# A change to a kernel

A Trainium2 kernel in raw Bass. Each change is traced through the code before it is run; then its result is given, and at the end why.

## The inputs

From the reference program:

~~~python
D_MODEL = 1024
BATCH = 1
SEQ = 256
DEPTH = 1
CHUNK = 64
Q_BLOCK = 128
MEM_LEN = 256
MEM_HEADS = 4
MEM_DIM = D_MODEL // MEM_HEADS
FOX_DIM = 64
FOX_W = D_MODEL // 4
FOX_HEADS = FOX_W // FOX_DIM
DIFF_QK_DIM = 32
DIFF_V_DIM = 2 * DIFF_QK_DIM
DIFF_W = D_MODEL // 4
DIFF_HEADS = DIFF_W // DIFF_V_DIM
HGRN_DIM = 128
HGRN_W = D_MODEL - FOX_W - DIFF_W
HGRN_HEADS = HGRN_W // HGRN_DIM
MIX_W = FOX_W + DIFF_W + HGRN_W
IN_SIZES = (FOX_W, FOX_W, FOX_W, FOX_HEADS, DIFF_W, DIFF_W, DIFF_W, HGRN_W, HGRN_W, HGRN_W, HGRN_W)
IN_W = sum(IN_SIZES)
N_EXPERTS = 16
N_GROUPS = 4
EXPERTS_PER_GROUP = N_EXPERTS // N_GROUPS
TOP_K = 2
EXPERT_FF = D_MODEL // 2
ALPHA = (2 * DEPTH) ** 0.25
BETA = (8 * DEPTH) ** -0.25
LN_EPS = 1e-5
DEPTH_2 = 2
HEAD_DIM = 64
N_SLOTS = D_MODEL // HEAD_DIM
A_HEADS = 8
A_LATENT = 128
IDX_HEADS = 8
IDX_DIM = 64
A_TOPK_MAX = 256
B_HEADS = 8
B_KV_HEADS = 2
B_WINDOW = 128
C_HEADS = 16
C_KV_HEADS = 2
CMP_BLOCK = 32
CMP_STRIDE = 16
SLC_BLOCK = 64
def setup_inputs(seed=0):
    out = dict(first_inputs(seed))
    for name, value in second_inputs(seed + 1).items():
        if name != "x":
            out[name + "_2"] = value
    return out
def setup_inputs(seed=0):
    import zlib
    import numpy as np
    out = dict(_drawn_inputs(seed))
    spreads = {}
    factors = {'lam_k2': 8.0,
     'diff_norm_g': 2.829,
     'hgrn_norm_g': 3.123,
     'ev_ckv_gain_2': 8.0,
     'ev_sinks_2': 64.0,
     'od_pe_k_2': 27.071,
     'od_pe_v_2': 4.287}
    for name, (base, spread) in spreads.items():
        noise = np.random.default_rng([zlib.crc32(name.encode()), seed]).standard_normal(out[name].shape)
        drawn = base * np.exp(spread * noise) if base else spread * noise
        out[name] = jnp.asarray(drawn.astype(out[name].dtype))
    for name, factor in factors.items():
        out[name] = (out[name] * factor).astype(out[name].dtype)
    return out
~~~

## The kernel

This version passes the check below. Parts that the changes do not touch are left out, as marked.

~~~python
import math
from contextlib import ExitStack
import numpy as np
import concourse.bass as bass
from concourse import mybir
ALU = mybir.AluOpType
ACT = mybir.ActivationFunctionType
AX = mybir.AxisListType
F32 = mybir.dt.float32
R32 = mybir.dt.float32r
P = 128
T = 256
TT = T // P
D = 1024
KT = D // P
COLS = 256
RING = 6
RAW = 4
SLOT = KT * COLS
# ... lines 20 to 65 left out
    at, off = {}, 0
    for name, a in parts:
        at[name] = (off, a.shape[1])
# ... lines 69 to 86 left out
class Layer:
    def __init__(self, name, names, group, n_exp, ff, split):
        self.name, self.names, self.group, self.split = name, names, group, split
        self.slots, self.units, self.per = SLOTS // group, n_exp // group, ff // WIDE
        self.n = self.units * self.per
        self.rounds = T // self.slots
        self.ring = RING * group
        self.every = list(range(6 * group))
# ... lines 95 to 98 left out
    def nth(self, members, r, n, i, where="in"):
        c = members.index(i) + 1
        if where != "first":
            c -= sum(m >= 4 * self.group for m in members)
        if where == "last":
            c -= sum(m < 4 * self.group for m in members)
        return r * (self.n * len(members)) + n * len(members) + c
    def slot(self, i, where="in"):
        return i - 4 * self.group if where == "last" else i % RING
    def landing(self, r, n, i, where="in"):
# ... lines 109 to 116 left out
    def adds(self, r, u, k):
# ... lines 118 to 126 left out
        self.eng, self.sem, self.n = eng, sem, 0
# ... lines 128 to 132 left out
def two_block_kernel(nc, I, out):
    ctx = ExitStack()
    with ctx:
        def sb(name, shape):
            return ctx.enter_context(nc.sbuf_tensor(name, shape, F32))[tuple(slice(None) for _ in shape)]
        def sb_rounded(name, shape):
            everything = tuple(slice(None) for _ in shape)
            with nc.sbuf_tensor(name + "_rounded", shape, F32) as same:
                rounded = same[everything]
            return sb(name, shape), rounded
        def sem(name):
            return ctx.enter_context(nc.semaphore(name))
        ring, ring_r = sb_rounded("ring", [P, RING, SLOT])
# ... lines 146 to 226 left out
        mem_tok = yT[:].rearrange("p a b -> p (a b)").rearrange("p (a b) -> p a b", a=TT)
# ... lines 228 to 295 left out
        crowded = ctx.enter_context(nc.sbuf_tensor("crowded", [P, 2], mybir.dt.int32))
        g3 = sb("g3", [P, TT, 48])
        F = [ctx.enter_context(nc.psum_tensor(f"psF{i}", [P, 512], F32)) for i in range(4)]
        B = [ctx.enter_context(nc.psum_tensor(f"psB{i}", [P, 512], F32)) for i in range(4)]
        def pair(bank, w=T):
            return bank[:, 0:2 * w].rearrange("p (a b) -> p a b", a=2)
        x_in, mem_in, mem2_in = sem("x_in"), sem("mem_in"), sem("mem2_in")
        eye_in = sem("identity_in")
        weights_high, weights_low = sem("weights_high"), sem("weights_low")
        inputs_high, inputs_low = sem("inputs_high"), sem("inputs_low")
        consts_in, params_in, table_in = sem("consts_in"), sem("params_in"), sem("table_in")
        late_params_in = sem("late_params_in")
# ... lines 308 to 334 left out
        layers = {"moe1": Layer("moe1", ("w1", "w3", "w2"), 2, E1, FF1, False),
                  "moe2": Layer("moe2", ("moe_w_gate_2", "moe_w_up_2", "moe_w_down_2"), 1, E2, FF2, True)}
# ... lines 337 to 343 stand in the diff
        chunks = []
        freed = {}
        landed = [0] * RING
        ready_at = {}
        slot_of, held_before, holder = {}, {}, [None] * RING
        splits, split_no, hi_slot, hi_before = [], {}, {}, {}
# ... lines 350 to 353 left out
        def chunk(src, kt=KT, w=COLS, split=False):
# ... lines 355 to 372 left out
        units = []
        adds = []
        turned_by_halves = []
        def unit(stage, kind, args, dest, func=ACT.Copy, scale=1.0):
# ... lines 377 to 382 left out
        def span(stage):
            n = [i for i, u in enumerate(units) if u[0] == stage]
            return n[0], n[-1] + 1
# ... lines 386 to 395 left out
        def transposes(stage, src, dst, norm=None, rest=None):
# ... lines 397 to 410 left out
        def project(stage, kind, x, src, dest, c0, n, func=ACT.Copy, scale=1.0, plain=0):
# ... lines 412 to 415 left out
        def residual(stage, src, kt=KT):
# ... lines 417 to 476 left out
        def tiles(stage, first, n=4):
# ... lines 478 to 572 left out
        def attention(stage, items):
# ... lines 574 to 584 left out
            while m < len(maps):
                two = maps[m]["v"].shape[2] == 64
# ... lines 587 to 641 left out
        attention("mix3", [([nsa_maps(j)[branch] for branch in range(2) for j in (2 * a, 2 * a + 1)], yT[:, a, :])
                           for a in range(8)])
# ... lines 644 to 659 left out
        def halves_after(no, x):
            end = next(e for e in part_end if x < e)
            got = []
            for c in splits[no:]:
                if c >= end or any(b is not None and b > x for b in (held_before[c], hi_before[c])):
                    break
                got.append(c)
            return got
# ... lines 668 to 681 left out
        G, U, Y, Z = F[0], F[1], B[0:2], [F[2], F[3], B[2], B[3]]
        def experts_loop(fori, layer, unit):
            unit(0, True, False)
            if layer.per == 1:
                for u in range(1, layer.units - 1):
                    unit(u, False, False)
            else:
# ... lines 689 to 697 stand in the diff
                        one_round(again)
                else:
                    with eng.Fori(1, layer.rounds) as again:
                        one_round(again)
# ... lines 702 to 709 stand in the diff
                    sp.wait_ge(*freed[held_before[c]])
                for row, n, at, src in pieces:
                    _, a, w = src.shape
                    sp.dma_start(ring[row:row + n, slot_of[c], at:at + a * w].rearrange("p (a n) -> p a n", a=a),
                                 src).then_inc(w_in[slot_of[c]], 16)
# ... lines 715 to 718 left out
            def load_part(w, e, c, part, slot, landed_):
                kt = KT if part < 2 else 2
# ... lines 721 to 723 left out
            def load_dense(first, steps, before, views):
                def step(c, par, g, peeled):
                    for part, w in enumerate(views):
                        if peeled:
                            sp.wait_ge(*freed[held_before[first + 3 * par + part]])
                        elif part < 2:
                            sp.wait_ge(gu_ready, g * 2 - 2)
                        else:
                            sp.wait_ge(y_ready, g * 4 - 4)
# ... lines 733 to 748 left out
            def load_round(layer, views, r):
# ... lines 750 to 764 left out
                def load(u, s, n, i, where):
# ... lines 766 to 770 left out
                    if where == "last":
                        sp.wait_ge(layer.q["used"], layer.nth(layer.every, r, layer.n - 1, slot))
                    elif not first_use:
                        d, j = layer.before({"first": 0, "second": 1}.get(where), i)
                        prev = "first" if where == "first" or where == "second" and d < 0 else "in"
                        sp.wait_ge(layer.q["used"], layer.nth(layer.every, r, n + d, j, prev))
                    elif isinstance(r, int) and r == 0:
                        sp.wait_ge(*freed[held_before[layer.first + i % RING]])
# ... lines 779 to 796 left out
                if not (isinstance(r, int) and r == 0):
                    sp.wait_ge(layer.q["used"], r * (layer.n * len(layer.every)))
                experts_loop(nc.sync.Fori, layer, unit)
                down(layer.units - 1, layer.per - 1, layer.n, "last")
            def load_routed(layer):
                views = routed_views(layer)
                load_round(layer, views, 0)
                sp.wait_ge(counted, 1 if layer.name == "moe1" else 2)
# ... lines 805 to 811 stand in the diff
            at = RAW
            for name in ("moe1", "dense", "moe2"):
# ... lines 814 to 816 left out
                if name == "dense":
                    _, steps, before = phases["dense"]
# ... lines 819 to 825 left out
            for t in range(TT):
                sp.wait_ge(ln_done, 10 + t)
                sp.dma_start(out[0, P * t:P * t + P, :], h[:, t]).then_inc(out_stored, 16)
            sp.wait_ge(out_stored, 16 * TT)
        @block.gpsimd
        def _(pool):
            pool.wait_ge(w_in[3], 16)
            for cut in (slice(0, EYE.start), slice(EYE.stop, CONST_WIDE.shape[1])):
                pool.dma_start(cw[:, cut], I["const_wide"][:, cut]).then_inc(consts_in, 16)
# ... lines 835 to 906 left out
            first, steps, _ = phases["dense"]
            def low_down(i, par):
                pool.wait_ge(dense_hi_down, i * 2 + (par + 1))
                slot, quarter = 3 * par + 2, SLOT // 4
                for a in range(4):
                    cut = slice(quarter * a, quarter * a + quarter)
# ... lines 913 to 936 left out
        def _(pe):
            mm = nc.tensor.matmul
            def weights(c):
                pe.wait_ge(w_in[slot_of[c]], ready_at[c])
                _, kt, w = chunks[c]
# ... lines 942 to 957 left out
            def split_weights(c):
                pe.wait_ge(weights_low, split_no[c] + 1)
                _, kt, w = chunks[c]
# ... lines 961 to 965 left out
            def emit(u):
                stage, kind, args, dest, _, _ = units[u]
# ... lines 968 to 974 left out
                if kind == "T" and args[1] in split_no and u in behind_norm:
                    whi, wlo = split_weights(args[1])
                    for a in input_pairs[of][1]:
                        for j in range(2):
                            cols = slice(P * j, P * j + P)
                            for k in (2 * a, 2 * a + 1):
                                pair_ready(of, k)
                                first, last_ = k == 2 * input_pairs[of][1][0], k == 2 * input_pairs[of][1][-1] + 1
                                last = product(bank[:, T * j:T * j + T], whi[:, k, cols], wlo[:, k, cols], x_hi_[:, k, :],
                                               x_lo_[:, k, :], first and j == 0, last_, True)
                elif kind == "T" and args[1] in split_no:
                    whi, wlo = split_weights(args[1])
                    for j in range(2):
                        cols = slice(P * j, P * j + P)
# ... lines 989 to 1000 left out
                elif kind == "T":
                    x, c, kt, w, _, _ = args
# ... lines 1003 to 1007 left out
                elif kind == "tok":
                    x, c, kt, w, c0, n = args
# ... lines 1010 to 1016 left out
                elif kind == "dup":
                    x, c, kt, w, c0, groups_ = args
# ... lines 1019 to 1024 left out
                elif kind == "tr":
                    src, j0, _ = args
# ... lines 1027 to 1061 left out
                elif kind == "sumsq":
                    lhs, sq, _ = args
# ... lines 1064 to 1111 left out
            def run(stage):
                for u in range(*span(stage)):
                    emit(u)
# ... lines 1115 to 1117 left out
            def turn_normed(norm):
                u0 = turned_by_halves[norm][1]
                for t in range(TT):
                    pe.wait_ge(normed_half, 3 * norm + t + 1)
                    for u in range(u0, u0 + 4):
# ... lines 1123 to 1126 left out
                        src, j0, _ = units[u][2]
# ... lines 1128 to 1132 left out
            def add(stage, early=0):
                a0, a1 = add_span(stage)
                ks = [2 * pair_ + b for pair_ in input_pairs[stage][1] for b in range(2)]
                def some(a, mine):
                    _, c, _, _ = adds[a]
# ... lines 1138 to 1264 left out
            def expert_steps(name):
                first, steps, before = phases[name]
                def gate_up(i, par, more):
                    for f in range(2):
                        n = 2 * (before + par) + f
                        pe.wait_ge(hid_ready, i * 4 + (n + 1))
                        for part in range(2):
# ... lines 1272 to 1274 left out
                            for k in range(KT):
                                cols = slice(P * f, P * f + P)
# ... lines 1277 to 1281 left out
                def down(i, par):
# ... lines 1283 to 1286 left out
                    for j in range(4):
                        t, c = j // 2, j % 2
                        pe.wait_ge(y_added, i * 8 + (4 * s + j + 1))
                        for f in range(2):
                            n, rows, cols = (2 * s + f) % 4, slice(P * t, P * t + P), slice(512 * c, 512 * c + 512)
                            last = product(B[j][:, :], hid_hi[:, n, rows], hid_lo[:, n, rows], hi[:, f, cols],
                                           lo[:, f, cols], f == 0, f == 1)
                        last.then_inc(y_ready, 1)
                per_step_pair(nc.tensor.Fori, steps, gate_up, down)
                pe.wait_ge(y_added, 4 * (before + steps) + CREDIT)
# ... lines 1297 to 1303 stand in the diff
                    return slice(layer.slots * g, layer.slots * g + layer.slots)
                def chunk(n, i, where):
                    if not layer.split:
                        place = layer.place(n, i)
                        slot = place % layer.ring
                        pe.wait_ge(q["w_in"][slot], (r * layer.n + (place // layer.ring + 1)) * 16)
                        return (raw(slot),)
                    slot = layer.slot(i, where)
                    pe.wait_ge(q["low_dve"], layer.nth(layer.every, r, n, i, where))
# ... lines 1313 to 1316 left out
                def gate_up(n, part, j, where):
                    bank, ws = (G, U)[part], weights_of(n, 2 * part + j, where, 4)
                    for k in range(4):
                        kk, first_, last_ = 4 * j + k, j == 0 and k == 0, j == 1 and k == 3
                        for g in range(group):
# ... lines 1322 to 1324 left out
                            else:
                                ins = mm(bank[rows(g), :], xgT[:, kk, rows(g)], ws[g][0][:, k, :], start=first_, stop=last_)
                            if k == 3:
                                ins.then_inc(q["used"], 1)
                def down(u, s, n, where, next_rows=None):
                    pe.wait_ge(q["turned_dve" if layer.split else "turned_act"], steps_done + n)
                    if s == 0:
                        past(q["y_dve"], 2 * units_done + 2 * u)
                    for j in range(2):
# ... lines 1334 to 1342 stand in the diff
                                        ins = product(Y[c][:, :], hiddenT_hi[:, ff, :], hiddenT_lo[:, ff, :],
                                                      ws[g][0][:, f, cols], ws[g][1][:, f, cols], first_, last_)
                                    else:
                                        ins = mm(Y[c][rows(g), :], hiddenT[:, ff, rows(g)], ws[g][0][:, f, cols],
# ... lines 1347 to 1352 stand in the diff
                        ins = nc.tensor.transpose(Z[0][:, P * f:P * f + P], hidden_tok[:, P * f:P * f + P], eye)
                    ins.then_inc(q["turned"], 1)
                def gather(u, spare):
                    buf = u % 3 if per == 1 else 0
                    pe.wait_ge(q["picked"], units_done + u + 1)
                    if spare is not None:
                        pe.wait_ge(q["added"], spare)
                    halves_h = (h_hi, h_lo_of[layer.name])
                    for a in range(2):
                        cols = slice(512 * a, 512 * a + 512)
# ... lines 1363 to 1367 left out
                def turn_rows(u):
                    rows_ = xg_rows1 if per == 1 else xg_rows2
                    for a in range(2):
                        pe.wait_ge(q["rows_saved"], (units_done + u) * 2 + 2)
                        for k in range(4):
                            kk = 4 * a + k
                            cols = slice(kk, None, KT) if per == 1 else slice(P * kk, P * kk + P)
                            ins = nc.tensor.transpose(Z[2 + a][:, P * k:P * k + P], rows_[:, cols], eye)
                        ins.then_inc(q["slots_ready"], 1)
                def marks(u):
                    buf = u % 3 if per == 1 else 0
                    pe.wait_ge(q["gates"], units_done + u + 1)
                    for t in range(TT):
                        nc.tensor.transpose(Z[1][:, P * t:P * t + P], pick_r[:, buf, t, :], eye)
                    for g in range(group):
                        for t in range(TT):
                            ins = mm(Z[1][rows(g), 2 * P:2 * P + 1], pick_r[:, buf, t, rows(g)],
                                     gate_cols[:, buf, t, g:g + 1], start=(t == 0), stop=(t == TT - 1))
# ... lines 1386 to 1394 stand in the diff
                        mm(bank[:, :], pickT[:, t, :].bitcast(R32), halves_y[layer.name][1][:, c, :].bitcast(R32), start=False, stop=True)\
                            .then_inc(q["scattered"], 1)
# ... lines 1397 to 1399 left out
                def step(u, s, begin, end):
                    n, begins = u * per + s, begin and s == 0
                    where = "first" if begins else "in"
                    if s == 0:
                        xs = 2 if layer.split else 1
                        pe.wait_ge(q["slots_act"], (units_done + u) * xs + xs)
                        pe.wait_ge(q["slots_dve"], (units_done + u) * xs + xs)
# ... lines 1407 to 1410 left out
                    scattered = per == 1 and (isinstance(u, int) and u >= 2) or per > 1 and s == 1 and not begin
                    if not begins:
                        if s == 2:
                            pe.wait_ge(q["added"], layer.adds(r, u, 0))
                        elif per == 1 and (u >= 2 or not (isinstance(r, int) and r == 0)):
                            pe.wait_ge(q["added"], layer.adds(r, u - 2, 0))
# ... lines 1417 to 1423 left out
                    if per == 1 and not begin or per > 1 and s == 1:
                        mine = u if per > 1 else u - 1
                        if scattered:
                            pe.wait_ge(q["added"], layer.adds(r, out_of, 1))
                        marks(mine)
                    if s == per - 1 and not end:
                        gather(u + 1, layer.adds(r, out_of, 3) if scattered else None)
# ... lines 1431 to 1433 left out
                    elif next_rows is not None:
                        turn_rows(next_rows)
                def gate_up_wait(n):
                    past(q["hidden"], steps_done + n)
# ... lines 1438 to 1443 stand in the diff
                turn(layer.n)
                if per == 1:
                    pe.wait_ge(q["turned_act"], steps_done + layer.n)
                    scatter(units_ - 2)
                    pe.wait_ge(q["added"], layer.adds(r, units_ - 2, 1))
                    marks(units_ - 1)
                down(units_ - 1, per - 1, layer.n, "last")
                if per == 1:
                    pe.wait_ge(q["added"], layer.adds(r, units_ - 1, 0))
# ... lines 1453 to 1464 stand in the diff
            pe.wait_ge(table_in, 32)
            pe.wait_ge(set_up, 1)
            run("bias rows")
            pe.wait_ge(params_in, 16 * N_PARAMS)
            run("parameters turned")
# ... lines 1470 to 1487 left out
            pe.wait_ge(proj_saved, saved("mem1 queries"))
# ... lines 1489 to 1576 left out
        def _(act):
# ... lines 1578 to 1586 left out
                request()
                answer(ap_(std, veps, ACT.Sqrt))
            def half_root(t):
# ... lines 1590 to 1597 stand in the diff
                        act.wait_ge(*freed[hi_before[c]])
# ... lines 1599 to 1606 stand in the diff
            def feed_last(stage):
                weight_highs(adds[add_span(stage)[1] - 1][1])
            def save_one(u):
                save_unit(u)
                if chunk_done(u) is not None:
                    weight_highs(chunk_done(u))
            def save(stage, later=0):
                u0, u1 = span(stage)
                for u in range(u0, u1 - later):
# ... lines 1616 to 1627 left out
            def save_unit(u):
                    _, kind, args, dest, func, scale = units[u]
# ... lines 1630 to 1747 left out
            def token_highs(layer):
                ap_(h_hi.bitcast(R32), h[:], ACT.Copy).then_inc(layer.q["tokens_act"], 1)
            def routed_round(layer, r, later=None):
                q, per, units_ = layer.q, layer.per, layer.units
                steps_done, units_done = r * layer.n, r * units_
# ... lines 1753 to 1755 left out
                def high(n, i, where="in"):
                    slot = layer.slot(i, where)
                    act.wait_ge(q["w_in"][slot], layer.landing(r, n, i, where) * 16)
                    ap_(w_hi[slot].bitcast(R32), ring[:, slot], ACT.Copy).then_inc(q["high"], 1)
                def silu(n, where):
                    act.wait_ge(q["used"], layer.nth(layer.every, r, n, 2 * layer.group - 1, where))
                    past(q["hidden"], steps_done + n)
                    ap_(hidden_sg, G[:, :], ACT.Silu).then_inc(q["silu"], 1)
                def turned(n):
                    act.wait_ge(q["turned"], steps_done + n)
                    src = Z[0][:, :].rearrange("p (f s) -> p f s", f=4)
                    ap_(hiddenT_hi.bitcast(R32) if layer.split else hiddenT, src, ACT.Copy).then_inc(q["turned_act"], 1)
                def rows(u):
                    rows_ = xg_rows1 if per == 1 else xg_rows2
                    for a in range(2):
                        act.wait_ge(q["gathered"], (units_done + u) * 2 + (a + 1))
                        ap_(rows_[:, 512 * a:512 * a + 512], Z[2 + a][:, :], ACT.Copy).then_inc(q["rows_saved"], 1)
                def slots(u):
                    for a in range(2 if layer.split else 1):
                        act.wait_ge(q["slots_ready"], (units_done + u) * 2 + (a + 1))
                        src, cut = Z[2 + a][:, :].rearrange("p (k s) -> p k s", k=4), slice(4 * a, 4 * a + 4)
                        ap_(xgT_hi[:, cut].bitcast(R32) if layer.split else xgT[:, cut], src, ACT.Copy)\
# ... lines 1778 to 1785 stand in the diff
                        step(u, s, begin and s == 0, end and s == per - 1, end)
                def step(u, s, begins, ends, end):
# ... lines 1788 to 1791 left out
                    silu(n, where)
                    if not begins:
                        turned(n)
# ... lines 1795 to 1814 left out
                if later is not None:
                    later()
# ... lines 1817 to 1820 left out
                turned(layer.n)
                y_high(units_ - 1, layer.n, "last")
# ... lines 1823 to 1829 stand in the diff
            root()
            save("mem1 values")
            save("bias rows")
            save("parameters turned")
            act.wait_ge(proj_saved, saved("parameters turned"))
            act.wait_ge(params_in, 16 * N_PARAMS)
            save("ln0 transposed")
            forget = span("mix1")[0] + 3
            for u in range(*span("mix1")):
# ... lines 1839 to 1875 left out
            for u in squares:
                ap_(units[u][3], units[u][3], ACT.Exp, scale=-0.5).then_inc(proj_saved, 1)
# ... lines 1878 to 1890 left out
            first_sum(layers["moe1"], ALPHA1)
            token_highs(layers["moe1"])
            save("compressed bias")
            save("count1")
            routed_layer(layers["moe1"])
            save("mem2 transposed")
            first_highs("mem2 keys and values")
            root()
# ... lines 1899 to 1905 stand in the diff
                if i == 0:
                    first, end = span("mix2")
                    save_unit(first)
                    weight_highs(last_chunk("mem2 keys and values"))
                    for u in range(first, end):
                        if u > first:
                            save_unit(u)
                        if chunk_done(u) is not None:
                            weight_highs(chunk_done(u))
# ... lines 1915 to 1981 left out
        def _(dve):
# ... lines 1983 to 1994 left out
            def sums(src, j):
                for t in range(TT):
# ... lines 1997 to 2012 stand in the diff
                        weight_lows(chunk_done(u))
            def last_low(stage):
                weight_lows(adds[add_span(stage)[1] - 1][1])
            def input_pair(stage, i, x, halves_):
                first, order = input_pairs[stage]
                cut = slice(2 * order[i], 2 * order[i] + 2)
                hi_, lo_ = halves_
                V.tensor_copy(hi_[:, cut].bitcast(R32), x[:, cut]).then_inc(inputs_high, 1)
                dve.wait_ge(inputs_high, first + i + 1)
                V.tensor_tensor(lo_[:, cut].bitcast(R32), x[:, cut], hi_[:, cut], ALU.subtract).then_inc(inputs_low, 1)
            def inputs_turned(stage, transposed, x, halves_):
                for i in range(len(input_pairs[stage][1])):
                    dve.wait_ge(proj_saved, span(transposed)[0] + i + 1)
                    input_pair(stage, i, x, halves_)
            def inputs_attended(stage, i, group):
                dve.wait_ge(o_saved, group + 1)
# ... lines 2029 to 2043 left out
            def scale_normed(src, t, cut):
                V.tensor_scalar(h[:, t, cut], src[:, t, cut], mvar[:, t, 0:1], rstd[:, t:t + 1],
                                ALU.subtract, ALU.mult).then_inc(normed_half, 1)
# ... lines 2047 to 2087 left out
            def add(stage, alpha, behind=None):
                a0, a1 = add_span(stage)
                for a in range(a0, a1 - 1):
                    _, c, _, j = adds[a]
                    hs = h[:, :, COLS * j:COLS * j + COLS]
                    dve.wait_ge(res_ready, a + 1)
                    V.scalar_tensor_tensor(out=hs, in0=hs, scalar=alpha, in1=pair(F[a % 4]), op0=ALU.mult,
                                           op1=ALU.add).then_inc(res_added, 1)
                    dve.wait_ge(res_added, a + 1)
# ... lines 2097 to 2102 stand in the diff
                for t in range(TT):
                    if t == 0:
                        dve.wait_ge(res_half, halves_added[0])
                    else:
                        dve.wait_ge(res_ready, a1)
                    ins = V.scalar_tensor_tensor(out=h[:, t, cols], in0=h[:, t, cols], scalar=alpha,
                                                 in1=F[(a1 - 1 + t) % 4][:, 0:COLS], op0=ALU.mult, op1=ALU.add)
                    if t == 0:
                        do(ins)
                    else:
                        ins.then_inc(res_added, 1)
# ... lines 2114 to 2120 stand in the diff
                for m in bundle:
                    mp, (buf, n) = maps[m], s_of(m)
# ... lines 2123 to 2282 left out
            def dense_tokens():
                for a in range(4):
                    cut = slice(2 * a, 2 * a + 2)
                    dve.wait_ge(proj_saved, span("ln5 transposed")[0] + a + 1)
                    V.tensor_copy(x_hi[:, cut].bitcast(R32), hT[:, cut]).then_inc(tokens_hi, 1)
# ... lines 2288 to 2291 left out
            def expert_steps(name):
                first, steps, before = phases[name]
                def hidden(i, par, more):
                    for f in range(2):
# ... lines 2296 to 2300 left out
                        V.tensor_copy(hid_hi[:, n % 4].bitcast(R32), hid_all[:, n % 2]).then_inc(hid_parted, 1)
# ... lines 2302 to 2306 left out
                def gather(i, par, half=None):
                    s = before + par
                    for j in range(4) if half is None else (2 * half, 2 * half + 1):
# ... lines 2310 to 2314 left out
                                               op1=ALU.add).then_inc(y_added, 1)
                def gather_or_end(i, par):
# ... lines 2317 to 2323 stand in the diff
                        done = i * 8 + (4 * s + 2 * t + c + 1)
                        dve.wait_ge(y_added, done + CREDIT)
# ... lines 2326 to 2330 left out
                    do(sums_of(t))
                    norm_half(t)
# ... lines 2333 to 2339 stand in the diff
                    if not (isinstance(value, int) and value <= 0):
                        dve.wait_ge(semaphore, value)
# ... lines 2342 to 2344 left out
                def low(n, i, where="in"):
                    slot = layer.slot(i, where)
                    dve.wait_ge(q["high"], layer.nth(layer.every, r, n, i, where))
                    V.tensor_tensor(ring_r[:, slot].bitcast(R32), ring[:, slot], w_hi[slot], ALU.subtract)\
                        .then_inc(q["low_dve"], 1)
                def turned(n):
                    dve.wait_ge(q["turned_act"], steps_done + n)
                    V.tensor_tensor(hiddenT_lo.bitcast(R32), Z[0][:, :].rearrange("p (f s) -> p f s", f=4), hiddenT_hi,
                                    ALU.subtract).then_inc(q["turned_dve"], 1)
                def slots(u):
                    if layer.split:
                        for a in range(2):
                            cut = slice(4 * a, 4 * a + 4)
                            dve.wait_ge(q["slots_act"], (units_done + u) * 2 + (a + 1))
                            V.tensor_tensor(xgT_lo[:, cut].bitcast(R32), Z[2 + a][:, :].rearrange("p (k s) -> p k s", k=4),
                                            xgT_hi[:, cut], ALU.subtract).then_inc(q["slots_dve"], 1)
                    else:
                        dve.wait_ge(q["slots_ready"], (units_done + u) * 2 + 2)
                        V.tensor_copy(xgT[:, 4:8], Z[3][:, :].rearrange("p (k s) -> p k s", k=4)).then_inc(q["slots_dve"], 1)
                def hidden(n, where):
                    dve.wait_ge(q["silu"], steps_done + n + 1)
                    dve.wait_ge(q["used"], layer.nth(layer.every, r, n, 4 * group - 1, where))
                    V.tensor_tensor(hidden_tok, hidden_sg, U[:, :], ALU.mult).then_inc(q["hidden"], 1)
                def save_marks(u):
                    dve.wait_ge(q["marked"], units_done + u + 1)
                    V.tensor_copy(pickT.bitcast(R32), Z[1][:, 0:2 * P].rearrange("p (t s) -> p t s", t=TT))
                    V.tensor_copy(gate_slot, Z[1][:, 2 * P:2 * P + 1]).then_inc(q["marks_saved"], 1)
# ... lines 2372 to 2376 left out
                def scattered(u):
# ... lines 2378 to 2416 left out
                if not (isinstance(r, int) and r == 0):
                    V.tensor_scalar(route_slot, route_slot, -1.0 * layer.slots, None, ALU.add).then_inc(q["shifted"], 1)
                    dve.wait_ge(q["shifted"], r)
# ... lines 2420 to 2425 left out
                    low(0, 1, "first")
                slots(0)
# ... lines 2428 to 2433 stand in the diff
                    low(layer.n, 5, "last")
                    turned(layer.n)
                if per == 1:
                    scattered(units_ - 2)
                    save_marks(units_ - 1)
                y_low(units_ - 1)
# ... lines 2440 to 2447 stand in the diff
            first_lows("mem1 keys")
            lows_through("mem1 keys")
            def params():
                lows_through("mem1 values")
# ... lines 2452 to 2458 left out
            dve.wait_ge(x_in, 16)
# ... lines 2460 to 2486 left out
            def level_argument(lv):
                b = LEVELS[lv]
                cut = lambda x: x.rearrange("p h t -> p (h t)").rearrange("p (n a b) -> p n a b", a=2, b=b)
# ... lines 2490 to 2650 left out
        self.tensor, self.at = tensor, at
# ... lines 2652 to 2655 left out
def kernel(**inputs):
# ... lines 2657 to 2662 left out
    for name, a in named.items():
        a = np.ascontiguousarray(a)
        arrays[f"in_{name}_dram"] = a
        args[name] = nc.dram_tensor(f"in_{name}_dram", a.shape, mybir.dt.from_np(a.dtype), kind="ExternalInput").ap()
# ... lines 2667 to 2670 left out
~~~

## The check

Each version is built for the chip and then run in the instruction-level simulator with its race detector on. The run must end, and the outputs must be finite and agree with the reference within bounds. A version can fail by a data race, a semaphore race, a deadlock, NaN or inf, wrong values, a read of memory that it has not written, or a refusal by the build. The simulator fills memory that was never written with NaN and refuses most reads of bytes that still belong to an earlier tile.

## Change 1, to the kernel above

~~~diff
--- before.py
+++ after.py
@@ -337,7 +337,7 @@
         for name, layer in layers.items():
             layer.q = {k: sem(f"{name}_{k}") for k in (
                 "tokens_act", "tokens_dve", "picked", "gates", "gathered", "rows_saved", "slots_ready", "slots_act", "slots_dve", "high", "low_dve", "used",
-                "silu", "hidden", "turned", "turned_act", "turned_dve", "marked", "marks_saved", "y_act", "y_dve", "scattered", "shifted",
+                "silu", "hidden", "turned", "turned_act", "turned_dve", "marked", "marks_saved", "y_half", "y_act", "y_dve", "scattered", "shifted",
                 "added")}
             layer.q["w_in"] = [sem(f"{name}_weights_in{i}") for i in range(layer.ring)]
         chosen_ready, counted = sem("experts_chosen"), sem("experts_counted")
@@ -689,9 +689,10 @@
                 with fori(1, layer.units - 1) as u:
                     unit(u, False, False)
             unit(layer.units - 1, False, True)
-        def crowded_rounds(eng, layer, one_round):
+        def crowded_flag(eng, layer):
             at = list(layers).index(layer.name)
-            full = eng.value_load(crowded[P - 1:P, at:at + 1], min_val=0, max_val=1)
+            return eng.value_load(crowded[P - 1:P, at:at + 1], min_val=0, max_val=1)
+        def crowded_rounds(eng, layer, full, one_round):
             with eng.If(full > 0):
                 if layer.rounds == 2 or eng is nc.sync:
                     for again in range(1, layer.rounds):
@@ -702,8 +703,10 @@
         block = ctx.enter_context(nc.Block())
         @block.sync
         def _(sp):
-            sp.dma_start(mem_tok, I["mem"][0].rearrange("(t p) d -> p t d", p=P)).then_inc(mem_in, 16)
             sp.dma_start(eye, I["const_wide"][:, EYE]).then_inc(eye_in, 16)
+            for a in range(2):
+                cols = slice(D // 2 * a, D // 2 * a + D // 2)
+                sp.dma_start(mem_tok[:, :, cols], I["mem"][0].rearrange("(t p) d -> p t d", p=P)[:, :, cols]).then_inc(mem_in, 16)
             def load(c):
                 pieces, kt, w = chunks[c]
                 if held_before[c] is not None:
@@ -805,7 +808,7 @@
                 def again(r):
                     load_round(layer, views, r)
                     sp.wait_ge(layer.q["added"], layer.adds(r, layer.units, 0))
-                crowded_rounds(nc.sync, layer, again)
+                crowded_rounds(nc.sync, layer, crowded_flag(nc.sync, layer), again)
             for c in range(RAW):
                 load(c)
             sp.dma_start(h[:], I["x"][0].rearrange("(t p) d -> p t d", p=P)).then_inc(x_in, 16)
@@ -1297,7 +1300,7 @@
             def past(semaphore, value):
                 if not (isinstance(value, int) and value <= 0):
                     pe.wait_ge(semaphore, value)
-            def routed_round(layer, r):
+            def routed_round(layer, r, later=None):
                 q, per, units_, group = layer.q, layer.per, layer.units, layer.group
                 steps_done, units_done = r * layer.n, r * units_
                 def rows(g):
@@ -1334,9 +1337,9 @@
                         if j == 1 and next_rows is not None:
                             turn_rows(next_rows)
                         ws = weights_of(n, 4 + j, where, 2)
-                        for f in range(2):
-                            ff, first_, last_ = 2 * j + f, s == 0 and j == 0 and f == 0, s == per - 1 and j == 1 and f == 1
-                            for c in range(2):
+                        for c in range(2):
+                            for f in range(2):
+                                ff, first_, last_ = 2 * j + f, s == 0 and j == 0 and f == 0, s == per - 1 and j == 1 and f == 1
                                 cols = slice(512 * c, 512 * c + 512)
                                 for g in range(group):
                                     if layer.split:
@@ -1347,6 +1350,8 @@
                                                  start=first_, stop=last_)
                                     if f == 1 and c == 1:
                                         ins.then_inc(q["used"], 1)
+                                if last_ and c == 0:
+                                    ins.then_inc(q["y_half"], 1)
                 def turn(n):
                     pe.wait_ge(q["hidden"], steps_done + n)
                     for f in range(4):
@@ -1386,9 +1391,10 @@
                     ins.then_inc(q["marked"], 1)
                 def scatter(u, turned_n=None):
                     pe.wait_ge(q["marks_saved"], units_done + u + 1)
-                    pe.wait_ge(q["y_dve"], 2 * units_done + 2 * u + 2)
                     for k, (t, c) in enumerate(((0, 0), (0, 1), (1, 0), (1, 1))):
                         bank = Z[(1 + k) % 4]
+                        if k < 2:
+                            pe.wait_ge(q["y_dve"], 2 * units_done + 2 * u + 1 + k)
                         if k == 3 and turned_n is not None:
                             pe.wait_ge(q["turned_dve" if layer.split else "turned_act"], turned_n)
                         mm(bank[:, :], pickT[:, t, :].bitcast(R32), halves_y[layer.name][0][:, c, :].bitcast(R32), start=True, stop=False)
@@ -1438,6 +1444,8 @@
                 pe.wait_ge(q["tokens_dve"], 1)
                 gather(0, None)
                 turn_rows(0)
+                if later is not None:
+                    later()
                 experts_loop(nc.tensor.Fori, layer, unit)
                 if per == 1:
                     pe.wait_ge(q["added"], layer.adds(r, units_ - 2, 0))
@@ -1453,12 +1461,16 @@
                 scatter(units_ - 1)
                 pe.wait_ge(q["added"], layer.adds(r, units_, 0))
             def routed_layer(layer):
-                routed_round(layer, 0)
-                pe.wait_ge(counted, 1 if layer.name == "moe1" else 2)
-                crowded_rounds(nc.tensor, layer, lambda r: routed_round(layer, r))
+                full = []
+                def read_flag():
+                    pe.wait_ge(counted, 1 if layer.name == "moe1" else 2)
+                    full.append(crowded_flag(nc.tensor, layer))
+                routed_round(layer, 0, read_flag)
+                crowded_rounds(nc.tensor, layer, full[0], lambda r: routed_round(layer, r))
             pe.wait_ge(eye_in, 16)
-            pe.wait_ge(mem_in, 16)
-            run("mem1 transposed")
+            for u in range(*span("mem1 transposed")):
+                pe.wait_ge(mem_in, 16 if u < span("mem1 transposed")[0] + 2 else 32)
+                emit(u)
             pe.wait_ge(proj_saved, saved("mem1 transposed"))
             run("mem1 keys")
             run("mem1 values")
@@ -1590,8 +1602,8 @@
                 request()
                 answer(ap_(std[:, t:t + 1], veps[:, t:t + 1], ACT.Sqrt))
             highs = [0]
-            def weight_highs(x):
-                for c in halves_after(highs[0], x):
+            def weight_highs(x, most=None):
+                for c in halves_after(highs[0], x)[:most]:
                     _, kt, w = chunks[c]
                     act.wait_ge(w_in[slot_of[c]], ready_at[c])
                     if hi_before[c] is not None:
@@ -1599,8 +1611,8 @@
                     ap_(ring_r[:, hi_slot[c], 0:kt * w].bitcast(R32), ring[:, slot_of[c], 0:kt * w], ACT.Copy)\
                         .then_inc(weights_high, 1)
                     highs[0] += 1
-            def first_highs(stage):
-                weight_highs(units[span(stage)[0]][2][1] - 1)
+            def first_highs(stage, most=None):
+                weight_highs(units[span(stage)[0]][2][1] - 1, most)
             def feed(stage):
                 for a in range(add_span(stage)[0], add_span(stage)[1] - 1):
                     weight_highs(adds[a][1])
@@ -1778,8 +1790,11 @@
                             .then_inc(q["slots_act"], 1)
                 def y_high(u, n, where):
                     act.wait_ge(q["marks_saved"], units_done + u + 1)
-                    act.wait_ge(q["used"], layer.nth(layer.every, r, n, 6 * layer.group - 1, where))
                     for c in range(2):
+                        if c == 0:
+                            act.wait_ge(q["y_half"], units_done + u + 1)
+                        else:
+                            act.wait_ge(q["used"], layer.nth(layer.every, r, n, 6 * layer.group - 1, where))
                         ap_(halves_y[layer.name][0][:, c].bitcast(R32), Y[c][:, :], ACT.Identity, scale=gate_slot[:, 0:1]).then_inc(q["y_act"], 1)
                 def unit(u, begin, end):
                     for s in range(per):
@@ -1823,7 +1838,7 @@
             def routed_layer(layer, later=None):
                 routed_round(layer, 0, later)
                 act.wait_ge(counted, 1 if layer.name == "moe1" else 2)
-                crowded_rounds(nc.scalar, layer, lambda r: routed_round(layer, r))
+                crowded_rounds(nc.scalar, layer, crowded_flag(nc.scalar, layer), lambda r: routed_round(layer, r))
             save("mem1 transposed")
             first_highs("mem1 keys")
             save("mem1 keys")
@@ -1899,7 +1914,7 @@
             save("mem2 keys and values", later=2)
             for i in range(2):
                 if i == 1:
-                    first_highs("mix3")
+                    first_highs("mix3", 1)
                     half_root(0)
                     half_root(1)
                 save(f"ln{3 * i + 3} transposed")
@@ -1997,16 +2012,16 @@
                     ins = V.bn_stats(stats[:, t, j, :], src[:, t, COLS * j:COLS * j + COLS])
                 return ins
             lows = [0]
-            def weight_lows(x):
-                for c in halves_after(lows[0], x):
+            def weight_lows(x, most=None):
+                for c in halves_after(lows[0], x)[:most]:
                     _, kt, w = chunks[c]
                     dve.wait_ge(weights_high, split_no[c] + 1)
                     raw = ring[:, slot_of[c], 0:kt * w]
                     V.tensor_tensor(ring_r[:, slot_of[c], 0:kt * w].bitcast(R32), raw, ring_r[:, hi_slot[c], 0:kt * w],
                                     ALU.subtract).then_inc(weights_low, 1)
                     lows[0] += 1
-            def first_lows(stage):
-                weight_lows(units[span(stage)[0]][2][1] - 1)
+            def first_lows(stage, most=None):
+                weight_lows(units[span(stage)[0]][2][1] - 1, most)
             def lows_through(stage, later=0):
                 for u in range(span(stage)[0], span(stage)[1] - later):
                     if chunk_done(u) is not None:
@@ -2097,6 +2112,18 @@
                     sums(h, j)
                     if a + 2 < a1:
                         weight_lows(c)
+                two = []
+                for next_ in halves_after(lows[0], adds[a1 - 2][1]):
+                    _, kt, w = chunks[next_]
+                    for cut in (slice(0, kt * w // 2), slice(kt * w // 2, kt * w)):
+                        two.append((next_, cut))
+                def low_piece(next_, cut):
+                    dve.wait_ge(weights_high, split_no[next_] + 1)
+                    return V.tensor_tensor(ring_r[:, slot_of[next_], cut].bitcast(R32), ring[:, slot_of[next_], cut],
+                                           ring_r[:, hi_slot[next_], cut], ALU.subtract)
+                assert len(two) in (0, 2)
+                if two:
+                    low_piece(*two[0])
                 _, _, _, j = adds[a1 - 1]
                 cols = slice(COLS * j, COLS * j + COLS)
                 halves_added[0] += 1
@@ -2114,7 +2141,9 @@
                         dve.wait_ge(res_added, a1)
                     do(V.bn_stats(stats[:, t, j, :], h[:, t, cols]))
                     norm_half(t)
-                weight_lows(adds[a1 - 2][1])
+                if two:
+                    low_piece(*two[1]).then_inc(weights_low, 1)
+                    lows[0] += 1
                 if behind is not None:
                     behind()
             def score_bundle(bundle):
@@ -2317,7 +2346,7 @@
                     if not (isinstance(i, int) and i == (steps - 1) // 2):
                         gather(i, par)
                 per_step_pair(nc.vector.Fori, steps, hidden, gather_or_end)
-                first_lows("mix3")
+                first_lows("mix3", 1)
                 s, i = before, (steps - 1) // 2
                 def sums_of(t):
                     for c in range(2):
@@ -2333,7 +2362,7 @@
             def token_lows(layer):
                 dve.wait_ge(layer.q["tokens_act"], 1)
                 V.tensor_tensor(h_lo_of[layer.name].bitcast(R32), h[:], h_hi, ALU.subtract).then_inc(layer.q["tokens_dve"], 1)
-            def routed_round(layer, r):
+            def routed_round(layer, r, later=None):
                 q, per, units_, group = layer.q, layer.per, layer.units, layer.group
                 steps_done, units_done = r * layer.n, r * units_
                 def past(semaphore, value):
@@ -2428,6 +2457,8 @@
                 if layer.split:
                     low(0, 2, "first")
                     low(0, 3, "first")
+                if later is not None:
+                    later()
                 experts_loop(V.Fori, layer, unit)
                 if layer.split:
                     low(layer.n, 4, "last")
@@ -2440,8 +2471,9 @@
                 scattered(units_ - 1)
                 dve.wait_ge(q["added"], layer.adds(r, units_, 0))
             def routed_layer(layer):
-                routed_round(layer, 0)
-                crowded_rounds(V, layer, lambda r: routed_round(layer, r))
+                full = []
+                routed_round(layer, 0, lambda: full.append(crowded_flag(V, layer)))
+                crowded_rounds(V, layer, full[0], lambda r: routed_round(layer, r))
             V.memset(ones[:], 1.0).then_inc(hid_ready, CREDIT)
             V.memset(eps, EPS).then_inc(y_added, CREDIT)
             inputs_turned("mem1 keys", "mem1 transposed", memT, halves_mem)
~~~

### Trace

**Step 1: the hunks in order.**
- `layer.q` gains one semaphore, `y_half`, per layer.
- `crowded_rounds` is split: `crowded_flag` loads the register and `crowded_rounds` takes it as `full`.
- SP loads `eye` first, then `mem_tok` as two column halves. Both increment `mem_in` by 16.
- SP's routed layer passes a fresh flag, in the same place as before.
- PE `routed_round` gains `later`.
- PE `down` swaps the loops: `c` outer, `f` inner. It increments `y_half` after bank Y[0] is complete.
- PE `scatter` waits on `y_dve` per half.
- PE reads the flag after `turn_rows(0)`, before the expert loop.
- PE "mem1 transposed" waits on `mem_in` at 16 for two units, then at 32.
- ACT and DVE `weight_highs`, `weight_lows`, `first_highs` and `first_lows` gain `most`. mix3 uses 1.
- ACT `y_high` waits on `y_half` for c=0 and on `used` for c=1.
- DVE `add` cuts one low subtraction into two pieces around the last add.
- DVE reads its flag inside round 0.

**Step 2: `down` and `y_half`.** Is the count one per unit? For j=0, `last_` is false. At s=per-1, j=1, c=0, f=1, `last_` holds once after the g loop, so there is one increment. For u=0 ACT waits on `units_done + 1`, for u=1 on `units_done + 2`, and for the last u on `units_done + units_`. These match.

Does any instruction carry two increments? `used` is attached at f=1, c=1 and `y_half` at c=0, so none does. `used` still counts `group` per j, as before. The start flag falls on s=0, j=0, f=0, which is the first matmul into each Y[c] for each g. With group 2 the row sets start at 0 and 64, which are different quadrants, so no open group is cleared by the other.

**Step 3: early `y_high`.** Can ACT read Y[0] while PE writes the same bank? After the `y_half` matmul, PE writes Y[1], which is another bank. The Trainium skill's PSUM page says different banks run clean and that matmuls complete in program order, so the increment covers both g. The next write of Y[0] is behind `past(q["y_dve"], 2 * units_done + 2 * u)`.

Could ACT overwrite `halves_y` hi while `scatter(u-1)` reads it? In the printed tail PE runs `scatter(units_ - 2)`, then `marks(units_ - 1)`, then `down`. `y_half` comes from that later `down`, so it follows the scatter. The middle trips' scatter line is partly left out; ACT also retains its `marks_saved` wait.

**Step 4: `scatter`.** k=0 uses c=0 and waits for 2u+1; k=1 uses c=1 and waits for 2u+2; k=2 and 3 reuse the halves already waited for. At u=0 the values are 1 and 2, and for the last unit 2·units_-1 and 2·units_. This is consistent if DVE increments once per half in order. `y_low` is left out, although the total of two per unit agrees with `past`.

**Step 5: the flag.** PE now waits on `counted` before its loop. Would DVE or another engine need PE first? The producer of `counted` is left out. PE has already performed `gather(0)` and `turn_rows(0)`, which DVE's `slots(0)` needs. DVE reads its flag with no printed wait, now earlier than before. Who writes `crowded` and what orders that write is left out, so this remains a minor doubt. `full[0]` is appended at trace time in round 0, before `crowded_rounds` uses it. Later rounds pass no `later`, so there is no second load.

**Step 6: the split low.** Does `low_piece(*two[0])` wait for a high half that depends on the last add? `halves_after(lows[0], adds[a1 - 2][1])` admits only chunks whose previous holders are at most chunk a1-2. `res_ready` has already reached a1-1 in the loop. ACT's `feed` covers `range(a0, a1 - 1)`, which includes a1-2, and needs no result of the last add. There is no cycle in these lines.

The two cuts, 0 to kt·w/2 and kt·w/2 to kt·w, cover the chunk. Only the second increments `weights_low`, and both are DVE instructions on one in-order queue. `assert len(two) in (0, 2)` needs at most one chunk. The chunk table is left out.

**Step 7: `most=1`.** ACT makes one high for mix3 and DVE one low. `highs[0]` and `lows[0]` advance together, so later calls take up the remainder in `splits` order. Where the next call stands for mix3 is left out. The first unit's chunk is the one prepared, so PE can start.

**Step 8: the `mem_in` loads.** SP issues, without a wait between them:
`sp.dma_start(mem_tok[:, :, cols], ...).then_inc(mem_in, 16)` for a=0 (columns 0:512) and a=1 (columns 512:1024). PE waits on
`16 if u < span("mem1 transposed")[0] + 2 else 32`.

The four units take column blocks in pairs: units 0 and 1 take 0:512, units 2 and 3 take 512:1024. The column mapping fits. Does 16 mean the first half has landed?

The Trainium skill's DMA page says each participating SDMA engine posts its own +1 and that engines finish independently. Both destinations have 128 partitions, so k=16 for each DMA. Suppose ten engines have finished both halves, giving 20, while six have finished neither. Then `mem_in` is 20, the wait at 16 passes, and six engines' partitions of columns 0:512 are still unwritten.

Does issue order on SP close it? The same page states that completion is not FIFO per issuing engine and warns exactly of two in-flight DMAs sharing one semaphore. No SP wait stands between a=0 and a=1, and no second semaphore exists. The value 16 can therefore be made of either DMA's increments. The wait at 32 is sound, because it is the full total.

**Step 9: does other printed code close it?** `table_in` is waited at 32, `out_stored` at `16 * TT` and `params_in` at `16 * N_PARAMS`; those are total waits. `pe.wait_ge(eye_in, 16)` comes before, and the `eye` DMA is issued before the halves, so it says nothing about them. The suspicion stands.

**Step 10: weighing.** The new PE wait at `mem_in` 16 sits at the start of the kernel, before any expert code. It can be met by mixed increments of two unordered DMAs, so it is a semaphore race. Its consequence is a transpose reading `mem_tok` too early, which a detector could also name a data race. The doubts about `crowded` and the assertion rest on unseen lines and come later or are weaker. The forecast is a semaphore race, with some chance that the detector takes DMAs of one queue as ordered and the version passes.

Verdict before the run: it fails with a semaphore race (chance of passing: 27 in 100).

### Result

The version failed with a semaphore race.

~~~text
SemaphoreRace: PE (I-2186) waits for semaphore $101 mem_in >= 16, which can be met by SP (I-53) (incremented it to 16) and also by SP (I-54) (incremented it to 32): on hardware the wait may pass after either.
~~~

## Trying a fix

Step 8 found this fault. SP (I-53) and SP (I-54) are its two `mem_tok` half loads, and PE (I-2186) is its wait for `mem_in` at 16. The repair must make each count belong to one load; a second semaphore does this while both loads stay in flight.

~~~diff
--- before.py
+++ after.py
@@ -302,4 +302,5 @@
         x_in, mem_in, mem2_in = sem("x_in"), sem("mem_in"), sem("mem2_in")
         eye_in = sem("identity_in")
+        mem_right_in = sem("mem_right_in")
         weights_high, weights_low = sem("weights_high"), sem("weights_low")
         inputs_high, inputs_low = sem("inputs_high"), sem("inputs_low")
@@ -707,5 +708,6 @@
             for a in range(2):
                 cols = slice(D // 2 * a, D // 2 * a + D // 2)
-                sp.dma_start(mem_tok[:, :, cols], I["mem"][0].rearrange("(t p) d -> p t d", p=P)[:, :, cols]).then_inc(mem_in, 16)
+                sp.dma_start(mem_tok[:, :, cols], I["mem"][0].rearrange("(t p) d -> p t d", p=P)[:, :, cols])\
+                    .then_inc((mem_in, mem_right_in)[a], 16)
             def load(c):
                 pieces, kt, w = chunks[c]
@@ -1470,5 +1472,5 @@
             pe.wait_ge(eye_in, 16)
             for u in range(*span("mem1 transposed")):
-                pe.wait_ge(mem_in, 16 if u < span("mem1 transposed")[0] + 2 else 32)
+                pe.wait_ge(mem_in if u < span("mem1 transposed")[0] + 2 else mem_right_in, 16)
                 emit(u)
             pe.wait_ge(proj_saved, saved("mem1 transposed"))
~~~

Each semaphore now counts one DMA, so 16 is the full total of that half. Units 0 and 1 wait for columns 0:512, and the later units add the wait for 512:1024. The patch takes one more semaphore, and a left-out wait for `mem_in` at 32 would hang. DVE's earlier read of `crowded` may be a second fault that this one hid. Those risks rest on unseen lines, so a pass is the likelier result. Chance of passing: 75 in 100.

The patched version passed the check.

The pass confirms that one semaphore per half removes the race; the patched version was not run on a chip. The patch cures the fault: each 16 is now the full count of one DMA, and SP still issues both halves without a wait between them. It gives up nothing of the change and spends one more semaphore. The repair did not have to give each load a count of its own: a wait at 32 before the first unit would also be sound, but would give up the change's separate wait for the first half. The column blocks of the four units stand in left-out lines.

## Why change 1 failed

By the Trainium skill's DMA page, only a DMA's full count shows that its data has landed. The engines that carry it finish independently, and completion is not FIFO per issuing engine, so two DMAs in flight on one semaphore can make up 16 between them.

A run on a chip could go wrong too: the page reports stale partitions on trn2 from this same pattern. Whether this kernel would read stale data there was not tried.

Before the change, one DMA and a single wait at 16 were sound.

The trace in hindsight. The forecast was right, and step 8 decided it; its example recounts correctly.

Step 10's allowance that the detector might take DMAs of one queue as ordered is refuted by the message. Step 9's contrast is printed in full only for `16 * TT`, the total of SP's stores to `out`; the loads behind `table_in` and `params_in` are left out.

Steps 3, 4, 5, 6 and 7 leaned in part on left-out lines: the middle scatter, `y_low`, the writer of `crowded`, the chunk table, the later mix3 calls. So did step 8's column mapping. The patched version keeps all those edits, so none of them stops it under this check; for the chip that settles nothing.

To carry over. When several DMAs share a semaphore, as when one is split, check every wait below the total: a partial count proves no particular part landed unless the increments that it leaves out are ordered after the wait or after the increments that it counts, so a wait below the total for one part needs such an order; a semaphore of its own for each part serves too.
